# A change to a kernel

A Trainium2 kernel in raw Bass. Each change is traced through the code before it is run; then its result is given, and at the end why.

## The inputs

From the reference program:

~~~python
D_MODEL = 1024
BATCH = 1
SEQ = 1024
DEPTH = 2
DEC_BATCH = 1
DEC_SEQ = 32
PAST_LEN = 2048
CHUNK = 64
A_HEADS = 4
A_HEAD_DIM = 64
A_WIDTH = A_HEADS * A_HEAD_DIM
A_CHUNK = 128
B_HEADS = 8
B_KV_HEADS = 2
HEAD_DIM = 64
B_WIDTH = B_HEADS * HEAD_DIM
B_KV_WIDTH = B_KV_HEADS * HEAD_DIM
IDX_HEADS = 4
IDX_DIM = 64
TOPK_MAX = 256
Q_BLOCK = 128
ROPE_THETA = 10000.0
C_GROUPS = 4
C_WIDTH = 256
CONV_WIDTH = 31
MIX_WIDTH = A_WIDTH + B_WIDTH + C_WIDTH
D_FF = -(-(8 * D_MODEL) // (3 * 256)) * 256
N_MOD = 6
EPS = 1e-6
IN_SIZES = (2 * A_WIDTH, B_WIDTH, B_KV_WIDTH, B_KV_WIDTH, IDX_HEADS * IDX_DIM, IDX_DIM, IDX_HEADS, 2 * C_WIDTH)
N_IN = 2 * A_WIDTH + B_WIDTH + 2 * B_KV_WIDTH + IDX_HEADS * IDX_DIM + IDX_DIM + IDX_HEADS + 2 * C_WIDTH
kernel_name = 'hybrid_streaming_encoder_step'
_drawn_inputs = setup_inputs
def setup_inputs(seed: int = 0) -> dict:
    key = jax.random.key(seed)
    kk = jax.random.split(key, 26)
    nrm = lambda k, shape, s: jax.random.normal(k, shape, jnp.float32) * s
    return {
        'x_prompt': nrm(kk[0], (BATCH, SEQ, D_MODEL), 1.0),
        'x_sample': nrm(kk[1], (DEC_BATCH, DEC_SEQ, D_MODEL), 1.0),
        'cache_k': nrm(kk[2], (DEPTH, DEC_BATCH, PAST_LEN, B_KV_HEADS, HEAD_DIM), 1.0),
        'cache_v': nrm(kk[3], (DEPTH, DEC_BATCH, PAST_LEN, B_KV_HEADS, HEAD_DIM), 1.0),
        'cache_kidx': nrm(kk[4], (DEPTH, DEC_BATCH, PAST_LEN, IDX_DIM), 1.0),
        'state_conv': nrm(kk[5], (DEPTH, DEC_BATCH, CONV_WIDTH - 1, C_WIDTH), 0.5),
        'c_prompt': nrm(kk[6], (BATCH, D_MODEL), 1.0),
        'c_sample': nrm(kk[7], (DEC_BATCH, D_MODEL), 1.0),
        'w_ada': nrm(kk[8], (DEPTH, D_MODEL, N_MOD * D_MODEL), 0.5 * D_MODEL ** -0.5),
        'b_ada': nrm(kk[9], (DEPTH, N_MOD * D_MODEL), 0.01),
        'g_norm1': 1.0 + nrm(kk[10], (DEPTH, D_MODEL), 0.01),
        'g_norm2': 1.0 + nrm(kk[11], (DEPTH, D_MODEL), 0.01),
        'w_in': nrm(kk[12], (DEPTH, D_MODEL, N_IN), D_MODEL ** -0.5),
        'w_spatial': nrm(kk[13], (DEPTH, A_HEADS, A_CHUNK, A_CHUNK), A_CHUNK ** -0.5),
        'b_spatial': 1.0 + nrm(kk[14], (DEPTH, A_HEADS, A_CHUNK), 0.1),
        'w_dw': nrm(kk[15], (DEPTH, CONV_WIDTH, C_WIDTH), CONV_WIDTH ** -0.5),
        'b_dw': nrm(kk[16], (DEPTH, C_WIDTH), 0.01),
        'g_cnorm': 1.0 + nrm(kk[17], (DEPTH, C_WIDTH), 0.01),
        'w_out': nrm(kk[18], (DEPTH, MIX_WIDTH, D_MODEL), MIX_WIDTH ** -0.5),
        'w_gate': nrm(kk[19], (DEPTH, D_MODEL, D_FF), D_MODEL ** -0.5),
        'w_up': nrm(kk[20], (DEPTH, D_MODEL, D_FF), D_MODEL ** -0.5),
        'w_down': nrm(kk[21], (DEPTH, D_FF, D_MODEL), D_FF ** -0.5),
        'g_final': 1.0 + nrm(kk[22], (D_MODEL,), 0.01),
    }
def setup_inputs(seed=0):
    import zlib
    import numpy as np
    out = dict(_drawn_inputs(seed))
    spreads = {}
    factors = {'b_ada': 3.325,
     'g_norm1': 4.915,
     'g_norm2': 8.0,
     'b_spatial': 3.802,
     'b_dw': 8.0,
     'g_cnorm': 8.0,
     'g_final': 5.646}
    for name, (base, spread) in spreads.items():
        noise = np.random.default_rng([zlib.crc32(name.encode()), seed]).standard_normal(out[name].shape)
        drawn = base * np.exp(spread * noise) if base else spread * noise
        out[name] = __import__('jax').numpy.asarray(drawn.astype(out[name].dtype))
    for name, factor in factors.items():
        out[name] = (out[name] * factor).astype(out[name].dtype)
    return out
~~~

## The kernel

This version passes the check below. Parts that the changes do not touch are left out, as marked.

~~~python
from contextlib import ExitStack
import numpy as np
import concourse.bass as bass
from concourse import mybir
ALU = mybir.AluOpType
ACT = mybir.ActivationFunctionType
AX = mybir.AxisListType
F32 = mybir.dt.float32
F32R = mybir.dt.float32r
BF16 = mybir.dt.bfloat16
U32 = mybir.dt.uint32
P = 128
D = 1024
KD = D // P
SEQ, DEC, PAST = 1024, 32, 2048
# ... lines 16 to 19 left out
QB = SEQ // P
# ... lines 21 to 31 left out
SAMPLE_KEYS = PAST + DEC
SEARCHED = list(range(2, QB))
WIDTHS = [(i + 1) * P for i in SEARCHED] + [SAMPLE_KEYS]
SC_AT = [sum(WIDTHS[:n]) for n in range(len(WIDTHS) + 1)]
NSRCH = len(WIDTHS)
BITS = 31
PAIRS_IN = {4: (0, 7), 5: (7, 14), 6: (14, 20)}
SAMPLE_IN = 7
CONV_IN = {8: 0, 9: 4, 10: 8, 11: 12}
CONV_LOADS, CONV_SLOTS = 16, 4
STATS_IN = {12: 0, 13: 1, 14: 2, 15: 3, 16: 4}
ST_GATE, ST_SAMPLED, ST_CONV = 0, 2, 3
STAT_MEAN_AFTER, STAT_VAR_AFTER = 1, 6
PAIR_AFTER = (0, 1, 2, 3, 4, 5, 6)
N_DOTS = 2 * sum(-(-w // 512) for w in WIDTHS[:-1])
# ... lines 47 to 54 stand in the diff
SAMPLE_CHUNKS = [(c, min(512, SAMPLE_KEYS - c)) for c in range(0, SAMPLE_KEYS, 512)]
N_SL = N_SS = len(SAMPLE_CHUNKS)
SAMPLE_PAIRS = (0, 5)
(S_KIW, S_QI0, S_QI1, S_CA0, S_CG0, S_CA1, S_CG1, S_AV0, S_AV1, S_AU0, S_AU1,
 S_K, S_V, S_Q0, S_Q1, S_Q2, S_Q3) = range(17)
IN_STRIPS = 17
OUT_STRIPS = 8
ROTATED = [S_KIW, S_QI0, S_QI1, S_K, S_Q0, S_Q1, S_Q2, S_Q3]
COPIED = [S_CA0, S_CG0, S_CA1, S_CG1, S_AV0, S_AV1, S_AU0, S_AU1, S_V]
FIRST_OUT = IN_STRIPS
FIRST_FF = FIRST_OUT + OUT_STRIPS
# ... lines 66 to 74 stand in the diff
V_COLS = 386
C_ID, C_ONES, C_MEAN, C_WK, C_GF, C_NSD = 0, P, 2 * P, 3 * P, 3 * P + 4 * NSRCH, 3 * P + 4 * NSRCH + 8
C_COLS = C_NSD + P
TILE = TOK * 4
ADA_PE, ADA_DVE = 5, 7
ZB = 4352
class Signal:
    def __init__(self, sem, per_layer, first=0):
        self.sem, self.per_layer, self.first = sem, per_layer, first
    def at(self, l, n):
        assert not isinstance(n, int) or isinstance(l, int) or n + self.first > 0
        return l * self.per_layer + (n + self.first)
def build(nc, a, o):
    a, o = dict(a), dict(o)
    with ExitStack() as ctx:
# ... lines 90 to 93 left out
        def place(name, off, shape, dt):
            size = int(np.prod(shape[1:])) * (2 if dt == BF16 else 4)
            assert base + off + size <= end, (name, base + off + size - end)
# ... lines 97 to 108 left out
        vaug = place("vaug", W_O, [P, QB + 1, 2, P], F32)
        PT_O = W_O + (QB + 1) * 2 * P * 4
        vnat = place("vnat", PT_O, [P, QB + 1, P], F32)
# ... lines 112 to 117 left out
        assert X_O + 5 * TILE + 2 * HPW * 4 + 2048 <= H_O
# ... lines 119 to 121 left out
        w_ada0 = [place(f"w_ada0_{s}", o, [P, 4, D], F32) for s, o in enumerate((H_O, H_O + 16384, R_O, R_O + 16384))]
# ... lines 123 to 129 left out
        assert CW_O + CONV_SLOTS * 4096 <= R_O + 6 * TILE
        qi = place("qi", R_O + 6 * TILE, [P, 2, TOK], F32)
        ki = place("ki", R_O + 8 * TILE, [P, TOK], F32)
        notsel = place("notsel", R_O + 6 * TILE, [P, SC_AT[-1]], BF16)
        SC_O = R_O + 9 * TILE
        score = place("score", SC_O, [P, SC_AT[-1]], F32)
        kcache = place("kcache", SC_O, [P, PAST], F32)
        vcache = place("vcache", SC_O + PAST * 4, [P, PAST // P, 2, P], F32)
        Z_O = SC_O + SC_AT[-1] * 4
# ... lines 139 to 164 left out
        at = [CS_O + 2 * TILE]
# ... lines 166 to 181 left out
        wi = small("wi", [P, QB + 1, 4], F32)
# ... lines 183 to 195 left out
        s_sgn = small("s_sgn", [P, NSRCH], F32)
        s_rank = small("s_rank", [P, NSRCH], F32)
        s_need = small("s_need", [P, NSRCH], F32)
        s_thr = small("s_thr", [P, NSRCH], U32)
        s_cand = small("s_cand", [P, NSRCH], U32)
        s_cnt = small("s_cnt", [P, NSRCH], F32)
        s_keep = small("s_keep", [P, NSRCH], U32)
        s_bit = small("s_bit", [P, 1], U32)
        s_tmp = small("s_tmp", [P, NSRCH], F32)
        ps = ctx.enter_context(nc.psum_tensor("ps", [P, 8, 512], F32))
# ... lines 206 to 218 left out
        DMA = 16
# ... lines 220 to 256 left out
        ki_stored = signal("ki_stored", DMA)
# ... lines 258 to 264 left out
        cand_ready = signal("cand_ready", 2 * BITS)
        counted = signal("counted", 2 * BITS)
        sel_ready = signal("sel_ready", NSRCH)
# ... lines 268 to 294 left out
        s_ready = signal("s_ready", N_L)
        s_taken = signal("s_taken", N_L)
        nm_ready = signal("nm_ready", QB + 1)
        st_ready = signal("st_ready", N_S + N_SS)
        p_ready = signal("p_ready", N_S + N_SS)
        pv_used = signal("pv_used", N_S + N_SS)
        recip_ready = signal("recip_ready", QB + 1)
        o_taken = signal("o_taken", QB + 1)
# ... lines 303 to 319 left out
        G_STRIP = [FIRST_FF + 2 * sum(GROUPS[:g]) + g * KD for g in range(len(GROUPS))]
        G_BLOCK = [sum(GROUPS[:g]) for g in range(len(GROUPS))]
        G_ADA = [2 * sum(GROUPS[:g]) + g for g in range(len(GROUPS))]
        assert G_ADA[-1] + 2 * GROUPS[-1] + 1 == 48
        DOTS = [(n, i, c, min(512, (i + 1) * P - c), hp) for n, i in enumerate(SEARCHED)
                for c in range(0, (i + 1) * P, 512) for hp in range(2)]
        assert len(DOTS) == N_DOTS
        samp_chunks = SAMPLE_CHUNKS
        def settle(eng):
            eng.sem_inc(carried.sem, 1)
# ... lines 330 to 332 left out
        def _(sp):
# ... lines 334 to 343 left out
            for l in range(DEPTH):
                def load_strip(j, src, nk=KD):
                    sp.wait_ge(w_ready.sem, w_ready.at(l, j))
                    settle(sp)
                    sp.dma_start(w_raw[:, 0:nk, :], src).then_inc(w_loaded.sem, 16)
                def load_ada(m, slot):
                    sp.wait_ge(ada_used.sem, ada_used.at(l, m - 1))
                    settle(sp)
# ... lines 352 to 355 left out
                settle(sp)
# ... lines 357 to 364 left out
                for j in range(IN_STRIPS):
                    if j:
                        load_strip(j, a["w_in"][l, j])
                    if j == S_QI1:
                        sp.wait_ge(h_ready.sem, h_ready.at(l, KD))
                        settle(sp)
                        for e in range(2):
                            sp.dma_start(kic[64 * e:64 * e + 64, :], a["kidx"][l]).then_inc(kic_loaded.sem, 16)
                    if j == S_QI1 + 1:
                        sp.wait_ge(idx_rot.sem, idx_rot.at(l, 1))
                        sp.dma_start(ki[64:128, :], ki[0:64, :]).then_inc(ki_twice.sem, 16)
                        settle(sp)
                        sp.dma_start(o["ki"][l], ki[0:64, :]).then_inc(ki_stored.sem, 16)
# ... lines 378 to 380 left out
                        settle(sp)
# ... lines 382 to 387 left out
                    if j == 9:
                        sp.wait_ge(hp_ready.sem, hp_ready.at(l, 2))
                        settle(sp)
# ... lines 391 to 393 left out
                        settle(sp)
# ... lines 395 to 399 left out
                    if j == S_Q2:
                        sp.wait_ge(kv_rot.sem, kv_rot.at(l, 1))
                        settle(sp)
                        sp.dma_start(o["k"][l], k[:]).then_inc(kv_stored.sem, 16)
                        sp.dma_start(o["v"][l], vT[:]).then_inc(kv_stored.sem, 16)
                    if j == S_Q3:
                        sp.wait_ge(st_done.sem, st_done.at(l, ST_SAMPLED + 1))
                        settle(sp)
# ... lines 408 to 413 left out
                settle(sp)
                for d in range(4):
                    bring_back(d)
                sp.wait_ge(sel_ready.sem, sel_ready.at(l, NSRCH))
                settle(sp)
                sp.dma_start(kcache[:], a["kcache"][l]).then_inc(kv_cached.sem, 16)
                sp.wait_ge(v_ones.sem, v_ones.at(l, 1))
                settle(sp)
                for n in range(2):
                    sp.dma_start(vcache[:, :, n, 0:HD], a["vcache"][l, :, :, n]).then_inc(kv_cached.sem, 16)
                for j in range(1, OUT_STRIPS):
                    load_strip(FIRST_OUT + j, a["w_out"][l, j])
                    if j == 1:
                        sp.wait_ge(c_ready.sem, c_ready.at(l, 2))
                        settle(sp)
# ... lines 429 to 434 left out
                for g, nf in enumerate(GROUPS):
# ... lines 436 to 455 left out
            for done in (ki_stored, kv_stored, av_stored, conv_stored):
                sp.wait_ge(done.sem, done.at(DEPTH, 0))
        @block.gpsimd
        def _(pool):
            for l in range(DEPTH):
# ... lines 461 to 479 left out
                for j in range(2, IN_STRIPS):
                    split_lo(j, j % 2)
                    if j - 2 in ROTATED:
                        rotate(ROTATED.index(j - 2))
                    if j == S_QI1 + 2:
                        pool.wait_ge(wsp_loaded.sem, wsp_loaded.at(l, 16))
                        settle(pool)
                        nc.gpsimd.affine_select(out=wsp[:], in_=wsp[:], compare_op=ALU.is_ge, fill=0.0, base=0,
                                                pattern=[[0, 4], [1, P]], channel_multiplier=-1).then_inc(wsp_masked.sem, 1)
                    if j - 2 in (S_CG0, S_CG1):
                        m = (S_CG0, S_CG1).index(j - 2)
                        pool.wait_ge(z_act.sem, z_act.at(l, COPIED.index(j - 2) + 1))
# ... lines 492 to 504 left out
        def _(act):
# ... lines 506 to 511 left out
            def norm(l, final=False):
# ... lines 513 to 517 left out
                for kk in range(KD):
                    act.wait_ge(xn_ready.sem, xn_ready.at(l, kk + 1))
                    if final:
# ... lines 521 to 524 left out
                        continue
# ... lines 526 to 529 left out
                    for c, (t0, t1) in enumerate(((0, SEQ), (SEQ, TOK))):
# ... lines 531 to 561 left out
            for l in range(DEPTH):
# ... lines 563 to 571 left out
                def count(step, scores):
                    act.wait_ge(cand_ready.sem, cand_ready.at(l, step + 1))
                    for n in scores:
                        rows = P if n < PSRCH else DEC
                        last = nc.scalar.activation(notsel[0:rows, SC_AT[n]:SC_AT[n + 1]],
                                                    score[0:rows, SC_AT[n]:SC_AT[n + 1]], ACT.Sign, scale=-1.0,
                                                    bias=s_cand[0:rows, n:n + 1].bitcast(F32),
                                                    accum_out=s_cnt[0:rows, n:n + 1])
                    last.then_inc(counted.sem, 1)
                def square_centred(s):
# ... lines 582 to 584 left out
                    for src, tmp, _ in stat_parts(s):
                        last = nc.scalar.activation(tmp, src, ACT.Square)
                    last.then_inc(st_sq.sem, 1)
                def deviation(s):
                    act.wait_ge(st_var.sem, st_var.at(l, s + 1))
                    for _, tmp, var in stat_parts(s):
                        nc.scalar.activation(tmp, var, ACT.Ln, bias=eps[:, 0:1], scale=1.0)
                    act.drain()
                    for _, tmp, _ in stat_parts(s):
                        last = nc.scalar.activation(tmp, tmp, ACT.Exp, scale=-0.5)
                    last.then_inc(st_rstd.sem, 1)
                searched = 0
                for j in range(IN_STRIPS):
# ... lines 598 to 601 left out
                    if j in COPIED:
                        act.wait_ge(w_used.sem, w_used.at(l, j + 1))
                        if j in (S_CA0, S_CA1):
                            m = (S_CA0, S_CA1).index(j)
# ... lines 606 to 610 left out
                        elif j in (S_CG0, S_CG1):
# ... lines 612 to 614 left out
                        elif j == S_V:
# ... lines 616 to 623 left out
                    for n in range(*PAIRS_IN.get(j + 1, (0, 0))):
# ... lines 625 to 634 left out
                    if j in SEARCH_AFTER:
                        with act.Fori(searched, searched + SEARCH_AFTER[j]) as b:
                            count(b, [n for n in ON_ACT if n < PSRCH])
                        searched += SEARCH_AFTER[j]
                split_hi(l, FIRST_OUT, 0)
                for m in range(2):
# ... lines 641 to 643 left out
                    nc.scalar.copy(vnat[:, 0:QB, :], ps[:, 6:8, :])
                    nc.scalar.copy(vnat[0:DEC, QB, :], ps[0:DEC, 5, 0:P]).then_inc(vn_ready.sem, 1)
                act.wait_ge(vaug_ones.sem, vaug_ones.at(l, 1))
                act.wait_ge(v_turned.sem, v_turned.at(l, 1))
                for n in range(2):
                    nc.scalar.copy(vaug[:, 0:QB, n, 0:HD],
                                   ps[:, 6:8, :].rearrange("p a (b n d) -> p (a b) n d", n=2, d=HD)[:, :, n, :])
                    last = nc.scalar.copy(vaug[0:DEC, QB, n, 0:HD], ps[0:DEC, 5, HD * n:HD * n + HD])
                last.then_inc(v_ready.sem, 1)
                def reciprocals(i, units, bank, w):
                    act.wait_ge(pv_used.sem, pv_used.at(l, units))
                    nc.scalar.activation(recip[:, :, 0:w], ps[64:128, bank:bank + 2, 0:w], ACT.Ln)
                    act.drain()
                    nc.scalar.activation(recip[:, :, 0:w], recip[:, :, 0:w], ACT.Exp, scale=-1.0)\
                        .then_inc(recip_ready.sem, 1)
                def exponentials(t, rows, bank, w):
                    act.wait_ge(st_ready.sem, st_ready.at(l, t + 1))
                    if t >= 2:
# ... lines 662 to 678 stand in the diff
                    exponentials(N_S + t, rows, SAMPLE_PAIRS[t % 2], w // rows * P)
                reciprocals(QB, N_S + N_SS, 3, P)
                act.wait_ge(o_taken.sem, o_taken.at(l, QB + 1))
                act.wait_ge(kv_stored.sem, kv_stored.at(l, 2 * 16))
                split_hi(l, FIRST_OUT + 1, 1)
                for kk in range(KD):
                    if kk == KD - 4:
                        for m in range(2):
                            act.wait_ge(st_done.sem, st_done.at(l, ST_CONV + m + 1))
                            nc.scalar.activation(mix[:, 6 + m, :], cy[:, m, :], ACT.Silu,
                                                 scale=vec[:, V_GCN + m:V_GCN + m + 1]).then_inc(c_ready.sem, 1)
# ... lines 690 to 692 left out
                with act.Fori(0, KD // 2) as d:
                    for e in range(2):
# ... lines 695 to 698 left out
                        for c, (t0, t1) in enumerate(((0, SEQ), (SEQ, TOK))):
# ... lines 700 to 711 left out
                for g, nf in enumerate(GROUPS):
                    with act.Fori(0, nf) as f:
                        j = f * 2 + G_STRIP[g]
                        act.wait_ge(gate_scaled.sem, gate_scaled.at(l, f + (G_BLOCK[g] + 1)))
                        for c, (t0, t1) in enumerate(((0, SEQ), (SEQ, TOK))):
# ... lines 717 to 734 left out
        def _(pe):
# ... lines 736 to 741 left out
            def strip(l, j, slot, bank, nk, hi, lo, k_ready=None, beside=None, more=0):
                pe.wait_ge(w_ready.sem, w_ready.at(l, j + 1))
                for kk in range(nk):
                    if k_ready is not None:
                        pe.wait_ge(k_ready[0].sem, k_ready[0].at(l, k_ready[1] + kk + 1))
                    for p, (wt, mv) in enumerate(((w_hi, hi), (w_hi, lo), (w_lo, hi))):
# ... lines 748 to 754 left out
                    if beside is not None:
# ... lines 756 to 766 left out
            for l in range(DEPTH):
                rms(l, 0)
                def dots(n):
                    _, i, c, w, pr = DOTS[n]
# ... lines 771 to 776 left out
                def sample_dots(c):
# ... lines 778 to 781 left out
                    settle(pe)
# ... lines 783 to 794 left out
                def convolve(n):
# ... lines 796 to 803 left out
                    settle(pe)
# ... lines 805 to 810 left out
                def mean(s):
                    if s == 0:
                        pe.wait_ge(z_act.sem, z_act.at(l, COPIED.index(S_AV1) + 1))
# ... lines 814 to 818 left out
                    for src, _, out in stat_parts(s):
# ... lines 820 to 827 left out
                def variance(s):
                    pe.wait_ge(st_sq.sem, st_sq.at(l, s + 1))
                    for _, tmp, out in stat_parts(s):
                        last = average(out, tmp)
                    last.then_inc(st_var.sem, 1)
                for j in range(IN_STRIPS):
                    if j >= 2:
                        if j - 2 in ROTATED:
                            pe.wait_ge(z_rot.sem, z_rot.at(l, ROTATED.index(j - 2) + 1))
                        else:
                            pe.wait_ge(z_act.sem, z_act.at(l, COPIED.index(j - 2) + 1))
# ... lines 839 to 844 left out
                    def beside(kk):
                        if j in PAIRS_IN:
                            first, end = PAIRS_IN[j]
                            if kk in PAIR_AFTER and first + PAIR_AFTER.index(kk) < end:
                                dots(first + PAIR_AFTER.index(kk))
# ... lines 850 to 861 left out
                    if j == S_QI1:
                        pe.wait_ge(mod_ready.sem, mod_ready.at(l, 1))
                        settle(pe)
                        for b in range(QB + 1):
                            n = P if b < QB else DEC
# ... lines 867 to 872 left out
                for m in range(2):
# ... lines 874 to 878 left out
                    for c in range(QB):
# ... lines 880 to 884 left out
                    for c in range(QB):
                        nc.tensor.matmul(ps[:, c // 2, (c % 2) * 256:(c % 2 + 1) * 256], vnat[:, c, :],
                                         wsp[:, 2 * m:2 * m + 2, :], start=True, stop=True)
                    nc.tensor.matmul(ps[:, 4, 0:2 * DEC], vnat[0:DEC, QB, :], wsp[0:DEC, 2 * m:2 * m + 2, 0:DEC],
                                     start=True, stop=True).then_inc(sp_ready.sem, 1)
                for c in range(QB):
# ... lines 891 to 894 left out
                def masked(i, kb):
                    return i in SEARCHED or kb == i
                def selection(i, c0, w):
                    if i in SEARCHED:
                        s0 = SC_AT[SEARCHED.index(i)]
                        return notsel[:, s0 + c0:s0 + c0 + w]
                    assert c0 == i * P
                    return notsel_diag[:]
                def pair_free(unit):
                    if unit in IN_PLACE_BEFORE:
                        kind, n = IN_PLACE_BEFORE[unit]
                        taken = s_taken if kind == "L" else p_ready
                        pe.wait_ge(taken.sem, taken.at(l, n + 1))
                def logits(s):
                    i, b, c, w = L_UNITS[s]
                    if i in SEARCHED and (b, c) == (0, 0):
                        pe.wait_ge(sel_ready.sem, sel_ready.at(l, SEARCHED.index(i) + 1))
                    pair_free(("L", s))
                    bank = PLACE["L", s]
# ... lines 914 to 920 left out
                    last.then_inc(s_ready.sem, 1)
                def st(t):
                    i, kb = S_UNITS[t]
                    if kb == 0:
                        pe.wait_ge(nm_ready.sem, nm_ready.at(l, i + 1))
                    pair_free(("S", t))
                    bank = PLACE["S", t]
                    for n in range(2):
                        nc.tensor.matmul(ps[:, bank + n, :], k[64 * n:64 * n + 64, kb * P:(kb + 1) * P],
                                         q[64 * n:64 * n + 64, :, i * P:(i + 1) * P], start=True, stop=False)
                    if masked(i, kb):
                        for n in range(2):
                            nc.tensor.matmul(ps[:, bank + n, :], selection(i, kb * P, P), neg_ident[:], start=False, stop=False)
                    for n in range(2):
                        last = nc.tensor.matmul(ps[:, bank + n, :], ones_r[:], negmax[:, 4 * n:4 * n + 4, :], start=False, stop=True)
                    last.then_inc(st_ready.sem, 1)
                def pv(t):
                    i, kb = S_UNITS[t]
                    if kb == 0 and i >= 1:
                        pe.wait_ge(o_taken.sem, o_taken.at(l, i))
                    pe.wait_ge(p_ready.sem, p_ready.at(l, t + 1))
                    for n in range(2):
# ... lines 943 to 958 stand in the diff
                pe.wait_ge(p_ready.sem, p_ready.at(l, N_S))
                settle(pe)
                for c, (c0, w) in enumerate(SAMPLE_CHUNKS):
                    if c >= 2:
                        pe.wait_ge(ss_taken.sem, ss_taken.at(l, c - 1))
                    bank = SAMPLE_PAIRS[c % 2]
                    for n in range(2):
                        r = slice(64 * n, 64 * n + 64)
                        nc.tensor.matmul(ps[:, bank + n, 0:w], q_samp[r, :], kcache[r, c0:c0 + w] if c0 < PAST else k[r, SEQ:TOK],
                                         start=True, stop=False)
                    for n in range(2):
# ... lines 970 to 972 left out
                def sst(t):
# ... lines 974 to 976 left out
                    if t == 0:
                        pe.wait_ge(nm_ready.sem, nm_ready.at(l, QB + 1))
                    if t >= 2:
                        pe.wait_ge(p_ready.sem, p_ready.at(l, N_S + t - 1))
                        settle(pe)
                    for kb in range(w // rows):
                        cols = slice(kb * P, (kb + 1) * P)
                        key0 = c0 + kb * rows
                        for n in range(2):
                            r = slice(64 * n, 64 * n + 64)
                            keys = kcache[r, key0:key0 + rows] if c0 < PAST else k[r, SEQ:TOK]
                            nc.tensor.matmul(ps[0:rows, bank + n, cols], keys, q[r, :, SEQ:TOK], start=(kb == 0), stop=False)
                    for kb in range(w // rows):
                        cols = slice(kb * P, (kb + 1) * P)
                        key0 = sample_at + c0 + kb * rows
# ... lines 992 to 998 left out
                def spv(t):
                    c0, w = SAMPLE_CHUNKS[t]
                    rows = min(P, w)
                    if t == 0:
                        pe.wait_ge(o_taken.sem, o_taken.at(l, QB))
                    pe.wait_ge(p_ready.sem, p_ready.at(l, N_S + t + 1))
                    for kb in range(w // rows):
                        for n in range(2):
                            vals = vcache[:, c0 // P + kb, n, :] if c0 < PAST else vaug[0:DEC, QB, n, :]
                            last = nc.tensor.matmul(ps[:, 3 + n, 0:P], vals, probs[(N_S + t) % 2][0:rows, n, kb * P:(kb + 1) * P],
                                                    start=(c0 + kb == 0), stop=(c0 >= PAST))
# ... lines 1010 to 1015 left out
                pe.wait_ge(o_taken.sem, o_taken.at(l, QB + 1))
# ... lines 1017 to 1032 left out
                for g, nf in enumerate(GROUPS):
                    with pe.Fori(1 if g == 0 else 0, nf) as f:
                        for e, taken in enumerate((gate_scaled, up_scaled)):
# ... lines 1036 to 1045 left out
        def _(dve):
# ... lines 1047 to 1075 left out
            def modulation(l):
# ... lines 1077 to 1082 left out
                for which, g0 in enumerate((V_G1, V_G2)):
# ... lines 1084 to 1091 left out
            nc.vector.memset(score[:], 0.0)
# ... lines 1093 to 1122 left out
            for l in range(DEPTH):
                norm(l)
                def rotate(bank, rows, dst, before):
                    z = ps[0:rows, bank:bank + NT, 0:TW]
                    nc.vector.tensor_tensor(as3(dst), z, as3(cos[0:rows, :]), ALU.mult)
                    if before is not None:
                        dve.wait_ge(before[0].sem, before[0].at(l, before[1]))
                    nc.vector.stream_shuffle(as3(swapped[0:rows, :]), z, swap_pairs).then_inc(z_rot.sem, 1)
                def count(out_col, n, scalar, compare):
                    rows = P if n < NSRCH - 1 else DEC
                    nc.vector.tensor_scalar(notsel[0:rows, SC_AT[n]:SC_AT[n + 1]], score[0:rows, SC_AT[n]:SC_AT[n + 1]],
                                            scalar, None, compare, ALU.add, accum_out=out_col[0:rows, n:n + 1])
                def start_search(n0, n1):
                    for n in range(n0, n1):
                        count(s_cnt, n, 0.0, ALU.is_ge)
                    dve.drain()
                    nc.vector.tensor_scalar(s_tmp[:, n0:n1], s_cnt[:, n0:n1], float(TOPK), None, ALU.is_ge)
                    dve.drain()
                    nc.vector.tensor_scalar(s_sgn[:, n0:n1], s_tmp[:, n0:n1], 2.0, -1.0, ALU.mult, ALU.add)
                    for need, c in ((s_rank, C_WK), (s_need, C_WK + 2 * NSRCH)):
                        nc.vector.tensor_tensor(need[:, n0:n1], s_tmp[:, n0:n1], con[:, c + n0:c + n1], ALU.mult)
                    dve.drain()
                    for need, c in ((s_rank, C_WK + NSRCH), (s_need, C_WK + 3 * NSRCH)):
                        nc.vector.tensor_tensor(need[:, n0:n1], need[:, n0:n1], con[:, c + n0:c + n1], ALU.add)
                    nc.vector.memset(s_thr[:, n0:n1], 0)
                    nc.vector.memset(s_bit[:], 1 << 30)
                    turn(n0, n1)
                    dve.drain()
                def turn(n0, n1):
                    for n in range(n0, n1):
                        rows = P if n < NSRCH - 1 else DEC
                        sc = score[0:rows, SC_AT[n]:SC_AT[n + 1]]
                        nc.vector.tensor_scalar(sc, sc, s_sgn[0:rows, n:n + 1], None, ALU.mult)
                def candidates(n0, n1):
                    nc.vector.tensor_scalar(s_cand[:, n0:n1], s_thr[:, n0:n1], s_bit[:, 0:1], None, ALU.bitwise_or)\
                        .then_inc(cand_ready.sem, 1)
                    dve.drain()
                    for n in range(n0, n1):
                        if n not in ON_ACT:
                            count(s_cnt, n, s_cand[:, n:n + 1].bitcast(F32), ALU.is_lt)
                    nc.vector.tensor_scalar(s_bit[:], s_bit[:], 1, None, ALU.logical_shift_right)
                    dve.drain()
                def decide(step, n0, n1):
                    dve.wait_ge(counted.sem, counted.at(l, step))
                    nc.vector.tensor_tensor(s_keep[:, n0:n1], s_cnt[:, n0:n1], s_need[:, n0:n1], ALU.is_le)
                    dve.drain()
                    nc.vector.copy_predicated(s_thr[:, n0:n1], s_keep[:, n0:n1], s_cand[:, n0:n1])
                    dve.drain()
                def search(first, n):
                    with dve.Fori(0, n) as b:
                        candidates(0, PSRCH)
                        decide(b + (first + 1), 0, PSRCH)
                def finish_search(n0, n1):
                    for n in range(n0, n1):
                        if n in ON_ACT:
                            rows = P if n < PSRCH else DEC
                            nc.vector.tensor_scalar(notsel[0:rows, SC_AT[n]:SC_AT[n + 1]], score[0:rows, SC_AT[n]:SC_AT[n + 1]],
                                                    s_thr[0:rows, n:n + 1].bitcast(F32), None, ALU.is_gt, ALU.add,
                                                    accum_out=s_cnt[0:rows, n:n + 1])
                        else:
                            nc.vector.memset(s_cnt[:, n:n + 1], 0.0)
                    thr = s_thr[:, n0:n1].bitcast(F32)
                    nc.vector.scalar_tensor_tensor(out=s_cand[:, n0:n1].bitcast(F32), in0=thr, scalar=1.5 * 2.0 ** -24,
                                                   in1=thr, op0=ALU.mult, op1=ALU.add)
                    dve.drain()
                    nc.vector.tensor_tensor(s_keep[:, n0:n1], s_cnt[:, n0:n1], s_rank[:, n0:n1], ALU.is_ge)
                    dve.drain()
                    nc.vector.copy_predicated(s_thr[:, n0:n1], s_keep[:, n0:n1], s_cand[:, n0:n1])
                    dve.drain()
                    turn(n0, n1)
                    nc.vector.tensor_tensor(s_tmp[:, n0:n1], thr, s_sgn[:, n0:n1], ALU.mult)
                    dve.drain()
                def select(n, ranks):
                    w = WIDTHS[n]
                    rows = P if n < NSRCH - 1 else DEC
                    sc = score[0:rows, SC_AT[n]:SC_AT[n + 1]]
                    ns = notsel[0:rows, SC_AT[n]:SC_AT[n + 1]]
                    rk = ranks[0:rows, 0:w]
                    thr = s_tmp[0:rows, n:n + 1]
                    nc.vector.tensor_scalar(rk, sc, thr, None, ALU.is_lt, ALU.add, accum_out=s_cnt[0:rows, n:n + 1])
                    nc.vector.tensor_scalar(ns, sc, thr, None, ALU.is_equal)
                    dve.drain()
                    nc.vector.tensor_tensor_scan(rk, ns, ns, 0.0, ALU.add, ALU.max)
                    dve.drain()
                    nc.vector.tensor_scalar(s_cnt[0:rows, n:n + 1], s_cnt[0:rows, n:n + 1], float(TOPK - w),
                                            rk[:, w - 1:w], ALU.add, ALU.add)
                    dve.drain()
                    nc.vector.scalar_tensor_tensor(out=ns, in0=rk, scalar=s_cnt[0:rows, n:n + 1], in1=ns,
                                                   op0=ALU.is_gt, op1=ALU.mult)
                    dve.drain()
                    last = nc.vector.scalar_tensor_tensor(out=ns, in0=sc, scalar=thr, in1=ns, op0=ALU.is_lt, op1=ALU.add)
                    return last
                def centre(s):
                    dve.wait_ge(st_mean.sem, st_mean.at(l, s + 1))
                    for src, _, mean in stat_parts(s):
                        last = nc.vector.tensor_tensor(src, src, mean, ALU.subtract)
                    last.then_inc(st_cent.sem, 1)
                def scale(s):
                    dve.wait_ge(st_rstd.sem, st_rstd.at(l, s + 1))
                    for src, tmp, _ in stat_parts(s):
# ... lines 1223 to 1244 left out
                searched = 0
                dve.wait_ge(rot_loaded.sem, rot_loaded.at(l, 16))
                settle(dve)
                for j in range(IN_STRIPS):
# ... lines 1249 to 1254 left out
                    elif j in (S_QI0, S_QI1):
                        rotate(bank, P, qi[:, j - S_QI0, :], (idx_rot, j - S_QI0 + 1))
                    elif j == S_K:
                        rotate(bank, P, k[:], (idx_rot, 3))
                    elif j in (S_Q0, S_Q1, S_Q2, S_Q3):
                        rotate(bank, P, q[:, j - S_Q0, :], (kv_rot, j - S_Q0 + 1))
                    if j == S_QI1:
# ... lines 1262 to 1264 left out
                        nc.vector.tensor_copy(wi[:, 0:QB, :], ps[:, 6, 0:4 * QB].rearrange("p (b h) -> p b h", h=4))
                        nc.vector.tensor_copy(wi[0:DEC, QB, :], ps[0:DEC, 6, 4 * QB:4 * QB + 4])
                        dve.drain()
                        for r, h in enumerate((0, 2, 1, 3)):
                            nc.vector.tensor_copy(wcol[DEC * r:DEC * (r + 1), :], wi[0:DEC, QB, h:h + 1])
                        dve.drain()
                        nc.vector.tensor_scalar(wsel[:], fold[:], wcol[:, 0:1], None, ALU.mult).then_inc(wi_ready.sem, 1)
                    for n in range(*PAIRS_IN.get(j + 1, (0, 0))):
                        sn, i, c, w, pr = DOTS[n]
                        sc = score[:, SC_AT[sn] + c:SC_AT[sn] + c + w]
# ... lines 1275 to 1287 left out
                    if j == 6:
                        for sn, i in enumerate(SEARCHED):
                            s0 = SC_AT[sn] + i * P + 64
                            nc.vector.memset(score[0:64, s0:s0 + 64], LOWEST)
                        dve.drain()
                        start_search(0, PSRCH)
                    if j + 1 == SAMPLE_IN:
                        for c, (c0, w) in enumerate(samp_chunks):
                            dve.wait_ge(samp_sum.sem, samp_sum.at(l, c + 1))
                            s0 = SC_AT[NSRCH - 1] + c0
                            nc.vector.tensor_copy(score[0:DEC, s0:s0 + w], ps[0:DEC, 7, 0:w]).then_inc(samp_taken.sem, 1)
# ... lines 1299 to 1308 left out
                    rounds = SEARCH_AFTER.get(j, 0)
                    if j + 1 in CONV_IN:
                        for group in range(2):
                            search(searched, 2)
                            take_conv(CONV_IN[j + 1] // 2 + group)
                            searched, rounds = searched + 2, rounds - 2
                    if rounds:
                        search(searched, rounds)
                        searched += rounds
                assert searched == BITS
                finish_search(0, PSRCH)
                assert searched == BITS
                for m in range(2):
                    dve.wait_ge(sp_ready.sem, sp_ready.at(l, m + 1))
                    for e in range(2):
                        r = slice(64 * e, 64 * e + 64)
                        bias = vec[r, V_BS + P * m:V_BS + P * (m + 1)]
                        prod = ps[r, 0:4, :].rearrange("p a (b e t) -> p (a b) e t", e=2, t=P)[:, :, e, :]
                        nc.vector.tensor_tensor(mix[r, m, 0:SEQ].rearrange("p (c t) -> p c t", t=P), prod,
                                                bias.unsqueeze(1).to_broadcast([64, QB, P]), ALU.add)
                        last = nc.vector.tensor_tensor(mix[r, m, SEQ:TOK], ps[r, 4, DEC * e:DEC * (e + 1)],
                                                       bias[:, 0:DEC], ALU.add)
                    last.then_inc(sp_taken.sem, 1)
                    dve.drain()
# ... lines 1333 to 1361 stand in the diff
                        .then_inc(nm_ready.sem, 1)
                def diagonals(i):
                    if i >= 1:
                        dve.wait_ge(st_ready.sem, st_ready.at(l, i * (i + 1) // 2))
                    spread(8, smax2[:, i % 2, 0, :])
                def output(i, bank, w, c0, c1):
                    dve.wait_ge(recip_ready.sem, recip_ready.at(l, i + 1))
                    for n in range(2):
                        last = nc.vector.tensor_tensor(mix[64 * n:64 * n + 64, 2:6, c0:c1],
# ... lines 1371 to 1405 stand in the diff
                dve.wait_ge(st_ready.sem, st_ready.at(l, N_S))
                spread(2, smax_s[:, :, N_SL])
                output(QB, 3, DEC, SEQ, TOK)
                for kk in range(KD):
                    dve.wait_ge(m_hi_ready.sem, m_hi_ready.at(l, kk + 1))
                    nc.vector.tensor_tensor(m_lo[:, kk, :], mix[:, kk, :], m_hi[:, kk, :].bitcast(F32), ALU.subtract)\
                        .then_inc(m_ready.sem, 1)
                def add_gated(which, d, bank, done):
                    for c, dst, src in (
                            (0, x[:, d, 0:2 * TW].rearrange("p (a b) -> p a b", a=2), ps[:, bank:bank + 2, 0:TW]),
                            (0, x[:, d, 2 * TW:SEQ], ps[:, bank + 2, 0:SEQ - 2 * TW]),
# ... lines 1417 to 1422 left out
                settle(dve)
# ... lines 1424 to 1428 left out
                with dve.Fori(0, KD // 2) as d:
                    for e in range(2):
# ... lines 1431 to 1434 left out
                        for c, (t0, t1) in enumerate(((0, SEQ), (SEQ, TOK))):
# ... lines 1436 to 1441 left out
                for g, nf in enumerate(GROUPS):
                    with dve.Fori(0, nf) as f:
# ... lines 1444 to 1451 left out
                        for c, (t0, t1) in enumerate(((0, SEQ), (SEQ, TOK))):
# ... lines 1453 to 1486 left out
def kernel(**inputs):
# ... lines 1488 to 1499 left out
    for j, c in enumerate(cols):
# ... lines 1501 to 1503 left out
    def strips(w, kb):
        return w.reshape(DEPTH, kb, P, -1, P).transpose(0, 3, 2, 1, 4)
# ... lines 1506 to 1512 left out
    assert vec.shape[2] == V_COLS
# ... lines 1514 to 1524 left out
    consts[:, C_WK:C_WK + NSRCH] = [2 * TOPK - w - 1 for w in WIDTHS]
    consts[:, C_WK + NSRCH:C_WK + 2 * NSRCH] = [w + 1 - TOPK for w in WIDTHS]
    for n, w in enumerate(WIDTHS):
        f, g = (2, w) if n in ON_ACT else (1, 0)
        consts[:, C_WK + 2 * NSRCH + n] = -f * (2 * TOPK - w - 1)
        consts[:, C_WK + 3 * NSRCH + n] = f * (w - (w + 1 - TOPK)) - g
# ... lines 1531 to 1557 left out
    a = {n[3:]: nc.dram_tensor(n, v.shape, F32, kind="ExternalInput").ap() for n, v in arrays.items()}
    a["xs"] = nc.dram_tensor("xs", (P, KD, TOK), F32, kind="Internal").ap()
    o = {n: nc.dram_tensor(f"out_{n}", s, F32, kind="ExternalOutput").ap() for n, s in shapes.items()}
# ... lines 1561 to 1573 left out
~~~

## The check

Each version is built for the chip and then run in the instruction-level simulator with its race detector on. The run must end, and the outputs must be finite and agree with the reference within bounds. A version can fail by a data race, a semaphore race, a deadlock, NaN or inf, wrong values, a read of memory that it has not written, or a refusal by the build. The simulator fills memory that was never written with NaN and refuses most reads of bytes that still belong to an earlier tile.

## Change 1, to the kernel above

~~~diff
--- before.py
+++ after.py
@@ -47,8 +47,9 @@
 L_UNITS = [(i, b, c, min(512, (i + 1) * P - c)) for i in range(QB) for b in range(4) for c in range(0, (i + 1) * P, 512)]
 S_UNITS = [(i, kb) for i in range(QB) for kb in range(i + 1)]
 N_L, N_S = len(L_UNITS), len(S_UNITS)
-ORDER = [u for i in range(-1, QB) for u in
-         [("L", n) for n, x in enumerate(L_UNITS) if x[0] == i + 1] + [("S", n) for n, x in enumerate(S_UNITS) if x[0] == i]]
+MIX = "LLLL" "LLLLS" "LLSLLS" "LLSLLSS" "LLLSLLLSLLSS" "LLLSLLLSLLSSS" "LLSLLSLLSLLSSS" "LLSLLSLLSLLSSSS" "SSSSSSSS"
+ORDER = [(kind, MIX[:at].count(kind)) for at, kind in enumerate(MIX)]
+assert MIX.count("L") == N_L and MIX.count("S") == N_S
 PAIRS = (0, 4, 6)
 PLACE = {u: PAIRS[at % 3] for at, u in enumerate(ORDER)}
 IN_PLACE_BEFORE = {u: ORDER[at - 3] for at, u in enumerate(ORDER) if at >= 3}
@@ -66,9 +67,10 @@
 STRIPS = FIRST_FF + 2 * FF + len(GROUPS) * KD
 PSRCH = NSRCH - 1
 SEARCH_AFTER = {6: 2, 7: 4, 8: 4, 9: 4, 10: 4, 11: 3, 12: 3, 13: 2, 14: 2, 15: 2, 16: 1}
-SEARCH_IN = {2: 1, 3: 2, 4: 3, 5: 4, 6: 4, 7: 4}
-SEARCH_BESIDE = {1: 1, 2: 2, 3: 2, 4: 3, 5: 4, 6: 1}
-assert sum(SEARCH_AFTER.values()) == BITS and sum(SEARCH_IN.values()) + sum(SEARCH_BESIDE.values()) == BITS
+assert sum(SEARCH_AFTER.values()) == BITS
+L_FIRST = [min(n for n, u in enumerate(L_UNITS) if u[0] == i) for i in range(QB)]
+STEPS_FROM, SEARCH_END = ORDER.index(("L", L_FIRST[2])), ORDER.index(("L", L_FIRST[7] + 6))
+STEP_AT = [ORDER[STEPS_FROM + s * (SEARCH_END - STEPS_FROM) // BITS] for s in range(BITS)]
 LN_EXP = "natural_log_exp_and_others"
 ON_ACT = (0, 4, 5, 6)
 V_G1, V_G2, V_BADA, V_BDW, V_GCN, V_BS = 0, 8, 16, 64, 128, 130
@@ -662,17 +664,20 @@
                         act.wait_ge(pv_used.sem, pv_used.at(l, t - 1))
                     nc.scalar.activation(probs[t % 2][0:rows, :, 0:w], ps[0:rows, bank:bank + 2, 0:w], ACT.Exp, scale=HD ** -0.5)\
                         .then_inc(p_ready.sem, 1)
-                for t, (i, kb) in enumerate(S_UNITS):
-                    if kb == 0:
-                        for _ in range(SEARCH_IN.get(i + 1, 0)):
-                            count(searched, [PSRCH])
-                            searched += 1
-                    if kb < SEARCH_BESIDE.get(i, 0):
+                ended = None
+                for kind, n in ORDER:
+                    if (kind, n) in STEP_AT:
                         count(searched, [PSRCH])
                         searched += 1
-                    exponentials(t, P, PLACE["S", t], 512)
-                    if kb == i:
-                        reciprocals(i, t + 1, 2, 512)
+                    if ended is not None:
+                        reciprocals(S_UNITS[ended][0], ended + 1, 2, 512)
+                        ended = None
+                    if kind == "S":
+                        exponentials(n, P, PLACE["S", n], 512)
+                        i, kb = S_UNITS[n]
+                        if kb == i:
+                            ended = n
+                reciprocals(QB - 1, N_S, 2, 512)
                 assert searched == 2 * BITS
                 for t, (c, w) in enumerate(SAMPLE_CHUNKS):
                     rows = min(P, w)
@@ -943,16 +948,16 @@
                         last = nc.tensor.matmul(ps[:, 2 + n, :], vaug[:, kb, n, :], probs[t % 2][:, n, :], start=(kb == 0),
                                                 stop=(kb == i))
                     last.then_inc(pv_used.sem, 1)
+                late = None
                 for kind, n in ORDER:
                     if kind == "L":
                         logits(n)
-                        continue
-                    st(n)
-                    i, kb = S_UNITS[n]
-                    if kb >= 1:
-                        pv(n - 1)
-                    if kb == i:
-                        pv(n)
+                    else:
+                        st(n)
+                    if late is not None:
+                        pv(late)
+                    late = n if kind == "S" else None
+                pv(late)
                 sample_at = SC_AT[NSRCH - 1]
                 pe.wait_ge(kv_cached.sem, kv_cached.at(l, 3 * 16))
                 pe.wait_ge(sel_ready.sem, sel_ready.at(l, NSRCH))
@@ -1333,29 +1338,18 @@
                     nc.vector.tensor_tensor(mix[:, m, :], mix[:, m, :], gu[:, m, :], ALU.mult).then_inc(gated.sem, 1)
                     select(m, rank).then_inc(sel_ready.sem, 1)
                     dve.drain()
-                def maxima(i, searched):
+                def largest(s):
+                    i, b, c, w = L_UNITS[s]
                     smax = smax2[:, i % 2]
-                    units = [s for s, u in enumerate(L_UNITS) if u[0] == i]
-                    beat = len(units) // 4
-                    for at, s in enumerate(units):
-                        b, c, w = L_UNITS[s][1:]
-                        if at == len(units) // 2 and i >= 2:
-                            output(i - 2, 2, P, (i - 2) * P, (i - 1) * P)
-                        if at % beat == 0 and at // beat < SEARCH_IN.get(i, 0):
-                            if at:
-                                decide(searched + at // beat, PSRCH, NSRCH)
-                            candidates(PSRCH, NSRCH)
-                        dve.wait_ge(s_ready.sem, s_ready.at(l, s + 1))
-                        bank = PLACE["L", s]
-                        nc.vector.tensor_reduce(smax[:, c // 512, :].rearrange("p (n b) -> p n b", n=2)[:, :, b],
-                                                ps[:, bank:bank + 2, 0:w], AX.X, ALU.max).then_inc(s_taken.sem, 1)
-                    dve.drain()
-                    if (i + 1) * P > 512:
-                        nc.vector.tensor_tensor(smax[:, 0, :], smax[:, 0, :], smax[:, 1, :], ALU.max)
+                    dve.wait_ge(s_ready.sem, s_ready.at(l, s + 1))
+                    bank = PLACE["L", s]
+                    nc.vector.tensor_reduce(smax[:, c // 512, :].rearrange("p (n b) -> p n b", n=2)[:, :, b],
+                                            ps[:, bank:bank + 2, 0:w], AX.X, ALU.max).then_inc(s_taken.sem, 1)
+                    if b == 3 and c + w == (i + 1) * P:
                         dve.drain()
-                    if i in SEARCH_IN:
-                        decide(searched + SEARCH_IN[i], PSRCH, NSRCH)
-                    return searched + SEARCH_IN.get(i, 0)
+                        if (i + 1) * P > 512:
+                            nc.vector.tensor_tensor(smax[:, 0, :], smax[:, 0, :], smax[:, 1, :], ALU.max)
+                            dve.drain()
                 def spread(n, of):
                     nc.vector.scalar_tensor_tensor(out=negmax[:, 0:n, :], in0=ident.unsqueeze(1).to_broadcast([P, n, P]), scalar=-1.0,
                                                    in1=of.unsqueeze(2).to_broadcast([P, n, P]), op0=ALU.mult, op1=ALU.mult)\
@@ -1371,35 +1365,47 @@
                                                        ps[0:64, bank + n, 0:4 * w].rearrange("p (b t) -> p b t", b=4),
                                                        recip[:, n, 0:4 * w].rearrange("p (b t) -> p b t", b=4), ALU.mult)
                     last.then_inc(o_taken.sem, 1)
-                searched = maxima(0, searched)
-                diagonals(0)
-                dve.wait_ge(ki_stored.sem, ki_stored.at(l, 16))
-                settle(dve)
-                start_search(PSRCH, NSRCH)
-                for i in range(QB):
-                    if i + 1 < QB:
-                        searched = maxima(i + 1, searched)
-                        for _ in range(SEARCH_BESIDE.get(i, 0)):
-                            candidates(PSRCH, NSRCH)
+                for at, (kind, n) in enumerate(ORDER):
+                    if (kind, n) in STEP_AT:
+                        if (kind, n) != STEP_AT[0]:
                             searched += 1
                             decide(searched, PSRCH, NSRCH)
-                        if i + 1 == QB - 1:
-                            assert searched == 2 * BITS
-                            finish_search(PSRCH, NSRCH)
+                        candidates(PSRCH, NSRCH)
+                    if at == SEARCH_END:
+                        searched += 1
+                        decide(searched, PSRCH, NSRCH)
+                        assert searched == 2 * BITS
+                        finish_search(PSRCH, NSRCH)
+                    if kind == "L":
+                        i = L_UNITS[n][0]
+                        if n == L_FIRST[i] + 1 and i >= 2:
+                            output(i - 2, 2, P, (i - 2) * P, (i - 1) * P)
+                        largest(n)
+                        if n + 1 == N_L or L_UNITS[n + 1][0] != i:
+                            if i == 0:
+                                diagonals(0)
+                                dve.wait_ge(ki_stored.sem, ki_stored.at(l, 16))
+                                settle(dve)
+                                start_search(PSRCH, NSRCH)
+                            elif 3 <= i < QB - 1:
+                                assert SC_AT[i - 1] >= WIDTHS[i - 1]
+                                select(i - 1, score[:, 0:WIDTHS[i - 1]]).then_inc(sel_ready.sem, 1)
+                                dve.drain()
+                    else:
+                        i, kb = S_UNITS[n]
+                        if (i, kb) == (QB - 1, 0):
+                            output(QB - 2, 2, P, (QB - 2) * P, (QB - 1) * P)
                             select(PSRCH, rank_samp).then_inc(sel_ready.sem, 1)
                             dve.drain()
                             nc.vector.memset(vcache[:, :, :, HD:P], 1.0).then_inc(v_ones.sem, 1)
-                        elif i >= 2:
-                            select(i, score[:, 0:WIDTHS[i]]).then_inc(sel_ready.sem, 1)
-                            assert SC_AT[i] >= WIDTHS[i]
-                            dve.drain()
-                        diagonals(i + 1)
-                for i in range(QB - 2, QB):
-                    output(i, 2, P, i * P, (i + 1) * P)
+                        if kb == i and i + 1 < QB:
+                            diagonals(i + 1)
                 for c, (c0, w) in enumerate(SAMPLE_CHUNKS):
                     dve.wait_ge(ss_ready.sem, ss_ready.at(l, c + 1))
                     bank = SAMPLE_PAIRS[c % 2]
                     nc.vector.tensor_reduce(smax_s[:, :, c], ps[:, bank:bank + 2, 0:w], AX.X, ALU.max).then_inc(ss_taken.sem, 1)
+                    if c == 1:
+                        output(QB - 1, 2, P, (QB - 1) * P, QB * P)
                 dve.drain()
                 nc.vector.tensor_reduce(smax_s[:, :, N_SL], smax_s[:, :, 0:N_SL], AX.X, ALU.max)
                 dve.drain()
~~~

### Trace

1. The diff, hunk by hunk.
 - Constants: `ORDER` comes from the string `MIX`. `PAIRS`, `PLACE` and `IN_PLACE_BEFORE` keep their rules. `SEARCH_IN` and `SEARCH_BESIDE` become `L_FIRST`, `STEPS_FROM`, `SEARCH_END` and `STEP_AT`.
 - ACT: counts, exponentials and reciprocals walk `ORDER`. Touched, among others: `cand_ready`, `counted`, `st_ready`, `pv_used`, `recip_ready`, `probs`, `recip`, banks 2-3.
 - PE: `pv` of an S unit is issued after the next unit, whatever its kind.
 - DVE: `maxima` becomes `largest(s)`.
 - DVE main walk: search steps, `output`, `select`, `diagonals` and the `vcache` memset hang on positions in `ORDER`. `output(7)` moves into the sample chunk loop at c=1.

2. Tables. `L_UNITS` has 4 units for each of i=0..3 and 8 for each of i=4..7, so N_L=48. N_S=36. The MIX strings hold L = 4,4,4,4,8,8,8,8,0 and S = 0,1,2,3,4,5,6,7,8, so both asserts hold. Group g holds L of i=g and S of i=g-1. Group starts are 0,4,9,15,22,34,47,61,76, and the length is 84. `L_FIRST` = 0,4,8,12,16,24,32,40. `STEPS_FROM` = 9. L46 stands at 61+9 = 70, so `SEARCH_END` = 70. Step s stands at 9+s*61//31: 9, 10, 12, ... and 68 for s=30. Since 61 > 31, the 31 entries are distinct.

3. Search counters. Both engines enter with searched=31. ACT at 9 runs `count(31)`, which waits for cand_ready 32. DVE's `candidates` at 9 supplies it. DVE at 10 sets searched=32 and waits for counted 32, which that ACT count gives. At 68 DVE waits for 61. At 70 it waits for 62, which the ACT count at 68 gives. Both end on 62 = 2*BITS. Each `candidates` follows a wait for the previous count, so `s_cand[:,6]` is not overwritten under an ACT read, and `s_cnt[:,6]` is read by `decide` before the next count may start.

4. Does `select`, now possible while ACT counts, touch ACT's data? ACT reads score columns 4224:6304 and writes the same columns of `notsel` plus `s_cnt[:,6]`. The selects inside the walk before `SEARCH_END` have n=2..5. Widths are 384,512,640,768,896,1024,2080 and SC_AT is 0,384,896,1536,2304,3200,4224,6304. `select(2)` uses scratch score 0:640 and reads 896:1536. `select(5)` uses scratch 0:1024 and reads 3200:4224. The scratch covers only scores already selected. It writes `s_cnt[:,n]` with n≤5 and `notsel` below 4224. `s_bit` and `s_cand` are not used by it. All bytes are disjoint from ACT's.

5. Does the selection reach PE in time? `logits` of i waits for sel_ready i-1. The loop over m gives 2, then the ends of L groups 3,4,5,6 give 3,4,5,6. The first L of i=4 is at 22 and its select follows L15 at 19. The first L of i=7 is at 61 and needs 6, given after L39 inside group 6. The sample selection at 76 gives 7. Every supply precedes its demand in `ORDER`.

6. PSUM pairs. `pair_free` waits on the consumer of the unit at at-3, s_taken or p_ready by kind. For position 11, S1 waits for S0 at 8: `p_ready` 1. For position 74, S26 waits for L47 at 71: `s_taken` 48. Pairs (0,1), (4,5) and (6,7) never meet banks 2-3. The first eight positions, L0..L7, and position 8, S0, match the old order, so the handover from the spatial product is as before.

7. Banks 2-3. `pv` of (i,0) waits for o_taken i. `output(i-1)` runs at the second L of group i+1 for i up to 6, and S(i,0) stands at its third position or later. For i=7, `output(6)` runs at 76 and pv(28) is issued at 77 after st(29). `output` waits for `recip_ready`, itself after ACT's read of partitions 64-127. So both readers have finished before a start=True write there. The Trainium skill's PSUM page reports an error for two engines in one bank and quadrant; here these semaphores keep them apart.

8. Can ACT's delayed reciprocals close a cycle? After S0 at 8, ACT at 9 first does count(31), which needs DVE at 9 to run `candidates`. DVE at 8 needs st_ready 1 for `diagonals(1)`, and PE gave it at 8. Then reciprocals(0) waits for pv_used 1. PE at 9 issues logits(8), needing sel_ready 1 and the taken unit at 6, then pv(0). DVE's `output(0)` at 10 comes after `candidates` at 10, so ACT is never waiting on a candidate held behind its own reciprocal. For the last groups: DVE `diagonals(7)` at 75 needs st_ready 28 (st at 75); PE at 76 does st(28), pv(27); ACT at 76 does reciprocals(6); DVE at 76 does output(6); PE at 77 passes o_taken 7. No cycle.

9. `probs` and `recip`. exp(t) waits for pv_used t-1. pv(t-2) is issued no later than the position of st(t-1), hence before st(t). Buffer t%2 is then free. `recip` is overwritten only after all pv of i, whose first waited for o_taken i, so the previous output has read it. After the loop PE issues pv(35) and ACT runs reciprocals(7, 36); the leftover `ended` is not used again.

10. `negmax` and `smax2`. `diagonals(i+1)` at the last S of group i+1 waits for st_ready (i+1)(i+2)/2, that is every st using the old `negmax`. `largest` of group i+1 finished earlier with a drain, plus the two-half maximum and a drain when (i+2)*128 > 512. The condition `b == 3 and c + w == (i + 1) * P` marks exactly the last unit. The parity buffer written next is the other one. The Trainium skill's VectorE page warns that same-engine read-after-write needs more than order; the drains stand there.

11. Search end and sample. `finish_search` at 70 rewrites `notsel` and turns score 6 after counted 62, so ACT is out. No later in-walk select touches column 6 before 76. `s_tmp[:,6]` survives. The `vcache` memset lies over score columns from 2048 on; it follows the sample select and a drain, and ACT's last count was at 68. The kcache load waits for sel_ready 7. The placement of `rank_samp` is left out; its use still precedes that load, between the same selection neighbours.

12. `output(7)` at chunk 1. PE's chunk 2 needs ss_taken 1 and chunk 3 needs ss_taken 2, both given before that output. ACT's reciprocals(7) needs only pv(35), issued before the chunks. `spv(0)` waits for o_taken 8, which output(7) gives as the eighth. The sample output is the ninth, matching QB+1. Sample pairs 0-1 and 5-6 follow p_ready 36.

13. Weighing. No step left an unordered access, a missing increment or an unwritten read. The riskiest new access is DVE's `select` beside ACT's counting; it closes on column ranges, `ns = notsel[0:rows, SC_AT[n]:SC_AT[n + 1]]` with n≤5 against `PSRCH`=6. The riskiest wait is the delayed reciprocal, closed by PE's `if late is not None: pv(late)` at the same position. The forecast is a pass, with some doubt from the left-out placements.

Verdict before the run: it passes the check (chance of passing: 88 in 100).

### Result

The version passed the check. It also gave the right result on a Trainium2 chip.

## Why change 1 passed

A near version failed with a data race:

~~~text
RaceCondition: Single-core race (core 0)
READ(smax2_138) without proper synchronization with prior op WRITE(smax2_138) which is DVE instruction #505, but this READ is only synchronized with DVE instructions through #504.
Prior Instruction I-12763 : DVE TensorReduce wait:S[s_ready]>=5 out=[dt.float32@smax2_138_set+16:[[32, 128], [4, 2]]] in=[dt.float32@ps_set+2048:[[4096, 128], [512, 2], [1, 256]]] op=AluOpType.max axis=AxisListType.X  update:S[s_taken]++1
[cut]
~~~

From that version to this one:

~~~diff
--- before.py
+++ after.py
@@ -48,5 +48,5 @@
 S_UNITS = [(i, kb) for i in range(QB) for kb in range(i + 1)]
 N_L, N_S = len(L_UNITS), len(S_UNITS)
-MIX = "LLLL" "LLSLL" "LLSLLS" "LLSLLSS" "LLLSLLLSLLSS" "LLLSLLLSLLSSS" "LLSLLSLLSLLSSS" "LLSLLSLLSLLSSSS" "SSSSSSSS"
+MIX = "LLLL" "LLLLS" "LLSLLS" "LLSLLSS" "LLLSLLLSLLSS" "LLLSLLLSLLSSS" "LLSLLSLLSLLSSS" "LLSLLSLLSLLSSSS" "SSSSSSSS"
 ORDER = [(kind, MIX[:at].count(kind)) for at, kind in enumerate(MIX)]
 assert MIX.count("L") == N_L and MIX.count("S") == N_S
~~~

The weak place is the hand-written `MIX`. `diagonals(i + 1)` runs at the last S of unit i and spreads `smax2[:, (i + 1) % 2, 0, :]`, so every L of i+1 must stand earlier, together with the drain that `largest` gives only under `if b == 3 and c + w == (i + 1) * P`.

Here "LLLLS" puts L4..L7 at positions 4..7 and S0 at 8. L7 drains, then `diagonals(1)` reads. Each later group through "LLSLLSLLSLLSSSS" also ends in S, after its last L.

The near version had "LLSLL": S0 at 6, after L4 and L5 only. Both strings hold four L and one S, so the count assert cannot tell them apart. The message names the prior write: a `TensorReduce` waiting for `s_ready` >= 5, which is L4 (b=0), into `smax2` offset 16, the half of parity 1. The read is likely the `spread` of `diagonals(1)`; nothing drained after L4, and the wait on `st_ready` 1 does not cover L4, since S0 at 6 had waited only for `nm_ready` 1 and, in `pair_free`, for `s_taken` 4 (L3). L6 and L7 had not written their maxima either; what values that gives was not run.

The rule, from the Trainium skill's VectorE page and the message alike: queue order on that engine does not make a read after write safe.

The trace in hindsight. The forecast was right. Step 10 decided it: it named `diagonals(i+1)`, the `smax2` buffer and the drain under the `b == 3` condition. It stated "finished earlier" without running positions, although steps 2 and 6 held the numbers (L7 at 7, S0 at 8), and step 13 named other places as riskiest. The result settles, for the simulator, step 11's doubt about the placement of `rank_samp`, which rested on left-out lines. The chip run gave the right result too.

To carry over. When a fixed loop nest is replaced by a hand-written order string, check for each consumer placed on one kind of unit that the last producing unit, and the drain attached to it, stand earlier in the string; totals per kind do not show this.
